# A change to a kernel

A Trainium2 kernel in raw Bass. Each change is traced through the code before it is run; then its result is given, and at the end why.

## The inputs

From the reference program:

~~~python
D_MODEL = 2048
BATCH = 1
SEQ = 256
DEPTH = 1
CTX_LEN = 256
GRID_W = 64
CHUNK = 128
EPS = 1e-6
ADA_CHUNKS = 6
R_HEADS = 8
R_DK = 64
R_DV = 128
R_QK = R_HEADS * R_DK
R_WIDTH = R_HEADS * R_DV
ROPE_BASE = 10000.0
M_HEADS = 4
M_DK = 128
M_DV = 256
M_QK = M_HEADS * M_DK
M_WIDTH = M_HEADS * M_DV
M_CONV = 3
M_N_GATES = 2 * 2 * M_HEADS
P_HEADS = 8
P_NKEYS = 128
P_EXPERTS = P_NKEYS * P_NKEYS
P_DQ = 256
P_TOPK = 16
P_BLOCK = 128
IN_SPLITS = (R_QK, R_QK, R_WIDTH, R_WIDTH, M_QK, M_QK, M_WIDTH, M_WIDTH, M_N_GATES, D_MODEL, D_MODEL)
IN_COLS = 2 * R_QK + 2 * R_WIDTH + 2 * M_QK + 2 * M_WIDTH + M_N_GATES + 2 * D_MODEL
N_MEM = 256
NEG = -1e30
POOL_WINDOWS = (2, 4, 8, 16)
POOL_GROUPS = 4
POOL_GW = D_MODEL // 8
POOL_W = POOL_GROUPS * POOL_GW
SWA_CONFIGS = ((128, 1), (512, 4), (2048, 16))
SWA_GROUPS = 3
SWA_HPG = 4
SWA_HEADS = SWA_GROUPS * SWA_HPG
HEAD_DIM = 128
SWA_QKV = SWA_HEADS * HEAD_DIM
SWA_OUT = SWA_HPG * HEAD_DIM
BLK = 128
GLA_HEADS = 4
def setup_inputs(seed=0):
    out = dict(first_inputs(seed))
    for name, value in second_inputs(seed + 1).items():
        if name != "x":
            out[name + "_2"] = value
    return out
def setup_inputs(seed=0):
    import zlib
    import numpy as np
    out = dict(_drawn_inputs(seed))
    spreads = {}
    factors = {}
    for name, (base, spread) in spreads.items():
        noise = np.random.default_rng([zlib.crc32(name.encode()), seed]).standard_normal(out[name].shape)
        drawn = base * np.exp(spread * noise) if base else spread * noise
        out[name] = jnp.asarray(drawn.astype(out[name].dtype))
    for name, factor in factors.items():
        out[name] = (out[name] * factor).astype(out[name].dtype)
    return out
~~~

## The kernel

This version passes the check below. Parts that the changes do not touch are left out, as marked.

~~~python
from contextlib import ExitStack
import numpy as np
import concourse.bass as bass
from concourse import mybir
F32 = mybir.dt.float32
F32R = mybir.dt.float32r
U32 = mybir.dt.uint32
ALU = mybir.AluOpType
ACT = mybir.ActivationFunctionType
AX = mybir.AxisListType.X
ds = bass.ds
P = 128
T = 256
TB = T // P
D = 2048
KB = D // P
# ... lines 17 to 22 left out
RQ, RK, RV, RG, MQ, MK, MV, MO, MG = 0, 512, 1024, 2048, 3072, 3584, 4096, 5120, 6144
GR, GM = 6160, 8208
N_GATES = 16
# ... lines 26 to 140 left out
def phase_modulation(nc, e):
    ring, ps = e.ring, e.ps
    with ExitStack() as ctx:
# ... lines 144 to 165 left out
        def _(sp):
# ... lines 167 to 169 left out
            ring.load_turn(sp, turn_of(e.io["w_in"][0], slice(RK, RK + CG)), ADA1)
# ... lines 171 to 228 left out
            dve.wait_ge(ada_ready, 1)
        @block.tensor
        def _(pe):
            pe.sem_inc(e.split.free, e.split.free_after(0))
            pe.wait_ge(rows_in, 160)
            pe.wait_ge(silu_done, 1)
            pe.transpose(ps[:, 6, 0:92], rows_b[:], e.ident[0:92, 0:92]).then_inc(rows_turned, 1)
            pe.transpose(ps[:, 7, 0:P], rows_a[:], e.ident[:]).then_inc(rows_turned, 1)
            pe.wait_ge(cols_ready, 1)
            for i in range(TILES):
                k, half = divmod(i, HALVES)
                ring.arrived(pe, i % SLOTS, i // SLOTS)
                for j in range(QUARTERS):
                    at = slice(j * TILE_M, (j + 1) * TILE_M)
                    mm = pe.matmul(ps[at, half], cond_wide[:, k], ring.tile[:, i % SLOTS, j], start=(k == 0), stop=(k == KB - 1),
                                   tile_position=(0, j * TILE_M))
                mm.then_inc(ring.used, 1)
                f = i - X_FROM
                if 0 <= f < KB:
                    if f == 0:
                        pe.wait_ge(xn_ready, 4)
                    if f >= 2:
                        pe.wait_ge(x_out, f - 1)
                    for j in range(4):
                        tr = pe.transpose(ps[:, 4 + f % 2, j * P:(j + 1) * P], normed[j][:, f * P:(f + 1) * P], e.ident[:])
                    tr.then_inc(x_turned, 1)
            for half in range(HALVES):
                pe.wait_ge(rows_out, half + 1)
                for i in range(CG // P):
                    tr = pe.transpose(ps[:, 6 + half, i * P:(i + 1) * P], cond_rows[:, half, i * P:(i + 1) * P], e.ident[:])
                tr.then_inc(cond_turned, 1)
    ring.turn += ADA1
def phase_projection(nc, e):
    ring, ps, io = e.ring, e.ps, e.io
    with ExitStack() as ctx:
        sem = phase_semaphores(nc, ctx)
        sb = lambda name, shape, dt=F32: ctx.enter_context(nc.sbuf_tensor(name, shape, dt))
        tb_done, cols_out, gates_in, gates_done = sem("tb_done"), sem("cols_out"), sem("gates_in"), sem("gates_done")
        split = e.split
        cond_tile = sb("cond_ring", [P, 4, TILE_K // 2, CG])
        w_gate = e.lat[:, 0, 0:KB * N_GATES].rearrange("p (k n) -> p k n", n=N_GATES)
        w_gate_split = sb("w_gate_split", [P, KB, 2, N_GATES], F32R)
        w_gate_hi, w_gate_lo = w_gate_split[:, :, 0], w_gate_split[:, :, 1]
        w_in, base = io["w_in"][0], ring.turn
        CHUNKS = ((RK, 0), (RV, 512), (RV + CG, 1024), (MK, 1536), (MV, 2048), (MV + CG, 2560), (MQ, None), (RQ, None))
        CONTEXT, GATES_AT = 6, 3
        QUARTERS = (8, 10, 10, 10, 10, 10, 6, 0)
        N = len(CHUNKS)
        BIAS_AT = CONTEXT * SLOTS + 4
        TILES = N * SLOTS
        width = [TB if at is None else 2 * TB for _, at in CHUNKS]
        first_out = [sum(width[:c]) for c in range(N)]
        first_quarter = [sum(QUARTERS[:c]) for c in range(N)]
        OUT_BANKS, SUM_BANK = 5, 7
        out_bank = lambda q: ps[:, 2 + q % OUT_BANKS]
        ADA1, ADA2 = 2 * D // CG, 4 * D // CG
        assert sum(QUARTERS) == ADA2 * SLOTS
        COND_SLOTS, PIECES, ACCS = 4, 2, 4
        SUM_GROUPS, SUM_M = 4, 32
        PIECE_K = TILE_K // PIECES
        BY_SCALAR = 2
        def quarters_of(m):
            c, t = divmod(m, SLOTS)
            start, count = first_quarter[c], QUARTERS[c]
            return range(start + count * t // SLOTS, start + count * (t + 1) // SLOTS)
        def sums_after(m):
            per = SLOTS * SUM_GROUPS
            return range(quarters_of(m - 1).start // per if m else 0, quarters_of(m).start // per)
        cond_acc = (e.lat[:, 0, 11 * CG:12 * CG], e.lat[:, 1, 11 * CG:12 * CG], e.lat[:, 1, 0:CG], sb("cond_acc", [P, CG])[:])
        ROWS_EACH = ADA2 // SUM_GROUPS
        pick = sb("cond_pick", [P, ROWS_EACH + SUM_M])
        cond_bias, cond_rows = e.lat[:, 0, RG:RG + CG], e.lat[:, 1, RG:RG + CG]
        group_rows = lambda j: slice(SUM_M * j, SUM_M * j + ROWS_EACH)
        bias_zero = sem("cond_bias_zero")
        gate_rows, gates_out, gates_turned = e.lat[0:2 * N_GATES, 0, 0:2 * T], sem("gates_out"), sem("gates_turned")
        cond_landed = [sem(f"cond_landed{s}") for s in range(COND_SLOTS)]
        cond_bias_in, cond_used, cond_summed, cond_done = sem("cond_bias_in"), sem("cond_used"), sem("cond_summed"), sem("cond_done")
        cond_ready, cond_stored, h_out, ctx_out = sem("cond_rows_ready"), sem("cond_stored"), sem("h1_out"), sem("ctx_h1_out")
        x_summed, x_ready, ctx_ready = sem("h1_summed"), sem("h1_ready"), sem("ctx_h1_ready")
        pick_ready, pick_zero, gate_hi_ready, gate_lo_ready = sem("pick_ready"), sem("pick_zero"), sem("gate_hi_ready"), sem("gate_lo_ready")
# ... lines 309 to 315 stand in the diff
            for m in range(TILES):
                c, t = divmod(m, SLOTS)
                for q in quarters_of(m):
                    g, s = divmod(q, SLOTS)
                    rows = k_tile(io["w_ada"][0], s, slice((g + ADA1) * CG, (g + ADA1 + 1) * CG))
                    for piece in range(PIECES * q, PIECES * (q + 1)):
                        at, first = piece % COND_SLOTS, piece % PIECES * PIECE_K
                        if piece >= COND_SLOTS:
                            sp.wait_ge(cond_used, piece - COND_SLOTS + 1)
                        sp.dma_start(cond_tile[:, at], rows[:, first:first + PIECE_K]).then_inc(cond_landed[at], 16)
                if m == BIAS_AT:
                    sp.wait_ge(bias_zero, 1)
                    for j in range(SUM_GROUPS):
                        sp.dma_start(cond_bias[group_rows(j)], rows_of_group(io["b_ada"][0, 2 * D:6 * D], j)).then_inc(cond_bias_in, 16)
                first = CHUNKS[c + 1][0] if c + 1 < N else GR
                ring.load(sp, t, k_tile(w_in, t, slice(first, first + CG)), base + c + 1)
            sp.wait_ge(cond_ready, 1)
            for j in range(SUM_GROUPS):
                sp.dma_start(rows_of_group(e.mod_rows[0], j), cond_rows[group_rows(j)]).then_inc(cond_stored, 16)
# ... lines 335 to 342 stand in the diff
                else:
                    act.wait_ge(x_summed, k - BY_SCALAR + 1)
                act.activation(e.hT_hi[:, k], e.hT[:, k], ACT.Identity, scale=e.scale1[:, k, 0:1], bias=e.ada[:, k, 0:1]).then_inc(h_out, 1)
            def modulate_ctx(k):
                scale, shift = e.scale1[:, k, 1:2], e.ada[:, k, 1:2]
                act.activation(e.ch_sum[k], e.chT[:, k], ACT.Identity, scale=scale, bias=shift)
                act.activation(e.chT_hi[:, k], e.chT[:, k], ACT.Identity, scale=scale, bias=shift).then_inc(ctx_out, 1)
            def modulate(first):
                for k in range(first, first + TILE_K, 2):
                    for half in (modulate_x, modulate_ctx):
                        half(k)
                        half(k + 1)
            def columns(c):
                first, at_context = CHUNKS[c]
                if c == N - 1:
                    act.wait_ge(cond_done, ADA2 // SUM_GROUPS)
                    act.wait_ge(gates_kept, 1)
                if c == CONTEXT:
                    act.wait_ge(gates_done, 1)
                for j in range(width[c]):
                    if j < width[c] - 1:
                        act.wait_ge(tb_done, sum(width[:c]) - c + j + 1)
                    else:
                        act.wait_ge(split.free, split.free_after((c + 1) * SLOTS))
# ... lines 367 to 372 stand in the diff
                    modulate((m + 1) * TILE_K)
                if m % SLOTS == 0 and m:
                    columns(m // SLOTS - 1)
                if m == SLOTS:
                    act.wait_ge(gates_in, 16)
                    act.activation(w_gate_hi, w_gate, ACT.Copy).then_inc(gate_hi_ready, 1)
            columns(N - 1)
        @block.gpsimd
        def _(pool):
            for m in range(TILES + 1):
                split.write_lo(pool, ring, (m % SLOTS, base + m // SLOTS), m)
                if m == 0:
                    pool.memset(pick[:], 0.0).then_inc(pick_zero, 1)
                    pool.wait_ge(pick_zero, 1)
                    pool.memset(pick[:, ROWS_EACH:ROWS_EACH + 1], 1.0).then_inc(pick_ready, 1)
                if m == SLOTS:
                    pool.wait_ge(gate_hi_ready, 1)
                    pool.tensor_tensor(w_gate_lo, w_gate, w_gate_hi, ALU.subtract).then_inc(gate_lo_ready, 1)
                if m == BIAS_AT - 1:
                    pool.wait_ge(split.free, split.free_after(CONTEXT * SLOTS))
                    pool.memset(cond_bias, 0.0).then_inc(bias_zero, 1)
        @block.tensor
        def _(pe):
            def lhs(k, j):
                if j < TB:
                    return e.h_split(k, j)
                cols = slice((j - TB) * P, (j - TB + 1) * P)
                return e.chT_hi[:, k, cols], e.chT_lo[k][:, cols]
            def dense(m):
                c, t = divmod(m, SLOTS)
                for h in range(2):
                    at = split.place(t, h)
                    if h == 0:
                        pe.wait_ge(split.first_ready, m + 1)
                    else:
                        pe.wait_ge(ring.used, (base + c) * SLOTS + t + 1)
                    for j in range(width[c]):
                        q = first_out[c] + j
                        if c == 0 and j in (0, TB):
                            pe.wait_ge(x_ready if j == 0 else ctx_ready, t * TILE_K + (h + 1) * split.HALF)
                        if t == 0 and h == 0 and q >= OUT_BANKS:
                            pe.wait_ge(cols_out, q - OUT_BANKS + 1)
                        for kk in range(split.HALF):
                            k = t * TILE_K + h * split.HALF + kk
                            (hi, lo), w_hi, w_lo = lhs(k, j), split.hi[:, at, kk], split.lo[:, at, kk]
                            pe.matmul(out_bank(q), hi, w_hi, start=(k == 0), stop=False, skip_group_check=True)
                            pe.matmul(out_bank(q), hi, w_lo, start=False, stop=False, skip_group_check=True)
                            mm = pe.matmul(out_bank(q), lo, w_hi, start=False, stop=(k == KB - 1), skip_group_check=True)
                        if j == width[c] - 1:
                            mm.then_inc(split.free, 1)
                        elif t == SLOTS - 1 and h == 1:
                            mm.then_inc(tb_done, 1)
            def gate_columns():
                pe.wait_ge(gate_lo_ready, 1)
                for j, (hi, lo) in enumerate(((lambda k: e.hT_hi[:, k], lambda k: e.hT_lo[:, :, k]), (lambda k: e.chT_hi[:, k], lambda k: e.chT_lo[k]))):
                    for k in range(KB):
                        pe.matmul(ps[0:2 * N_GATES, 1, j * T:(j + 1) * T], w_gate_split[:, k].rearrange("p a n -> p (a n)"), hi(k),
                                  start=(k == 0), stop=(k == KB - 1), skip_group_check=True)
                        mm = pe.matmul(ps[0:N_GATES, 1, j * T:(j + 1) * T], w_gate_hi[:, k], lo(k), start=False, stop=(k == KB - 1), skip_group_check=True)
                mm.then_inc(gates_done, 1)
            def turn_gates():
                pe.wait_ge(gates_out, 1)
                for j in range(2 * TB):
                    tr = pe.transpose(ps[:, 1, j * 2 * N_GATES:(j + 1) * 2 * N_GATES], gate_rows[:, j * P:(j + 1) * P], e.ident[0:2 * N_GATES, 0:2 * N_GATES])
                tr.then_inc(gates_turned, 1)
            for m in range(TILES):
                dense(m)
                if m == 0:
                    pe.wait_ge(pick_ready, 1)
                if m == CONTEXT * SLOTS - 1:
                    gate_columns()
                if m == CONTEXT * SLOTS + 2:
                    turn_gates()
                for r in sums_after(m):
                    pe.wait_ge(cond_summed, (r + 1) * SUM_GROUPS)
                    for j in range(SUM_GROUPS):
                        mm = pe.matmul(ps[SUM_M * j:SUM_M * (j + 1), 0], pick[:, ROWS_EACH - r:ROWS_EACH - r + SUM_M], cond_acc[j],
                                       start=(r == 0), stop=(r == ROWS_EACH - 1), skip_group_check=True, tile_position=(0, SUM_M * j))
                    mm.then_inc(cond_done, 1)
        @block.vector
        def _(dve):
            step = e.dve_step
            def sum_x(k):
                dve.tensor_scalar(x_sum(k), blocks(e.hT[:, k]), e.scale1[:, k, 0:1], e.ada[:, k, 0:1], ALU.mult, ALU.add).then_inc(x_summed, 1)
            def low_x(k):
                dve.wait_ge(h_out, k + 1)
                dve.tensor_tensor(x_lo(k), x_sum(k), blocks(e.hT_hi[:, k]), ALU.subtract).then_inc(x_ready, 1)
            def low_ctx(k):
                dve.wait_ge(ctx_out, k + 1)
                dve.tensor_tensor(e.chT_lo[k], e.ch_sum[k], e.chT_hi[:, k], ALU.subtract).then_inc(ctx_ready, 1)
            def quarter(q):
                g, s = divmod(q, SLOTS)
                so_far = ps[:, SUM_BANK]
                for piece in range(PIECES * q, PIECES * (q + 1)):
                    at = piece % COND_SLOTS
                    dve.wait_ge(cond_landed[at], (piece // COND_SLOTS + 1) * 16)
                    for kk in range(PIECE_K):
                        k = s * TILE_K + piece % PIECES * PIECE_K + kk
                        if k == KB - 1 and g >= ACCS:
                            dve.wait_ge(cond_done, g // SUM_GROUPS)
                        if k == 0:
                            x = dve.tensor_scalar(so_far, cond_tile[:, at, kk], e.cT[:, k, 0:1], None, ALU.mult)
                        else:
                            x = dve.scalar_tensor_tensor(so_far if k < KB - 1 else cond_acc[g % ACCS], cond_tile[:, at, kk], e.cT[:, k, 0:1], so_far,
                                                         ALU.mult, ALU.add)
                        if kk < PIECE_K - 1:
                            step(x)
                    x.then_inc(cond_used, 1)
# ... lines 481 to 491 stand in the diff
                if k % TILE_K == TILE_K - 1:
                    quarter(k // TILE_K)
            for q in range(KB // TILE_K, ADA2 * SLOTS):
                if q == first_quarter[CONTEXT] + GATES_AT:
                    dve.wait_ge(gates_done, 1)
                    dve.tensor_copy(gate_rows, ps[0:2 * N_GATES, 1]).then_inc(gates_out, 1)
                quarter(q)
            dve.wait_ge(gates_turned, 1)
            dve.wait_ge(e.gate_bias_in, 16)
            both = ps[:, 1, 0:8 * N_GATES].rearrange("p (j a g) -> p j a g", j=4, a=2)
            step(dve.tensor_tensor(e.gates[:], both[:, :, 0], e.gate_bias[:].unsqueeze(1).to_broadcast([P, 4, N_GATES]), ALU.add))
            dve.tensor_tensor(e.gates[:], both[:, :, 1], e.gates[:], ALU.add).then_inc(gates_kept, 1)
            dve.wait_ge(cond_done, ADA2 // SUM_GROUPS)
            dve.wait_ge(cond_bias_in, 16 * SUM_GROUPS)
            dve.tensor_tensor(cond_rows, ps[:, 0], cond_bias, ALU.add).then_inc(cond_ready, 1)
    ring.turn += N
    e.split_tiles += N * SLOTS
def load_tiles(sp, ring, sources, turn, skip=0):
    for n, src in enumerate(sources):
        if n >= skip:
            ring.load(sp, n % SLOTS, src, turn + n // SLOTS)
def pieces_of(first, count, turn):
    return [(n % SLOTS, turn + n // SLOTS) for n in range(first, first + count)]
def used_after(tiles, turn):
    return turn * SLOTS + tiles
class WeightSplit:
    HALF = TILE_K // 2
    def __init__(self, nc, ctx, sem, name):
        self.hi, self.lo = (ctx.enter_context(nc.sbuf_tensor(f"{name}_{part}", [P, 4, self.HALF, CG], F32R)) for part in ("hi", "lo"))
        self.hi_ready, self.first_ready, self.free = sem(f"{name}_hi_ready"), sem(f"{name}_first_ready"), sem(f"{name}_free")
    def place(self, slot, h):
        return (2 * slot + h) % 4
    def free_after(self, tiles):
        return tiles * 2 + 4
    def write_hi(self, act, ring, piece, m):
        slot, turn = piece
        ring.arrived(act, slot, turn)
        for h in range(2):
            act.wait_ge(self.free, m * 2 + (h + 1))
            act.activation(self.hi[:, self.place(slot, h)], ring.tile[:, slot, h * self.HALF:(h + 1) * self.HALF], ACT.Copy).then_inc(self.hi_ready, 1)
    def write_lo(self, pool, ring, piece, m, halves=(0, 1)):
        slot, _ = piece
        for h in halves:
            at = self.place(slot, h)
            pool.wait_ge(self.hi_ready, m * 2 + (h + 1))
            pool.tensor_tensor(self.lo[:, at], ring.tile[:, slot, h * self.HALF:(h + 1) * self.HALF], self.hi[:, at],
                               ALU.subtract).then_inc(ring.used if h else self.first_ready, 1)
def gemm_split(pe, ring, split, pieces, m, lhs, banks, wait_free, tb_done):
    n = len(pieces) * TILE_K
    for t, (slot, turn) in enumerate(pieces):
        for h in range(2):
            at = split.place(slot, h)
            if h == 0:
                pe.wait_ge(split.first_ready, m + (t + 1))
            else:
                pe.wait_ge(ring.used, turn * SLOTS + (slot + 1))
            for tb, out in enumerate(banks):
                if t == 0 and h == 0:
                    wait_free(tb)
                for kk in range(split.HALF):
                    k = t * TILE_K + h * split.HALF + kk
                    (hi, lo), w_hi, w_lo = lhs(k, tb), split.hi[:, at, kk], split.lo[:, at, kk]
                    pe.matmul(out, hi, w_hi, start=(k == 0), stop=False)
                    pe.matmul(out, hi, w_lo, start=False, stop=False)
                    mm = pe.matmul(out, lo, w_hi, start=False, stop=(k == n - 1))
                if tb == len(banks) - 1:
                    mm.then_inc(split.free, 1)
                elif t == len(pieces) - 1 and h == 1:
                    mm.then_inc(tb_done, 1)
def bank_blocks(e, bank):
    return e.ps[:, bank].rearrange("p (a b t) -> p a b t", a=2, b=TB)
def log_sigmoid_on_vector(dve, step, sems, use, z, u, w, out):
    neg_abs, exp_done, one_plus, ln_done = sems
    dve.scalar_tensor_tensor(u, z, -1.0, z, ALU.mult, ALU.min).then_inc(neg_abs, 1)
    dve.wait_ge(exp_done, use)
    dve.tensor_scalar(w, u, 1.0, None, ALU.add).then_inc(one_plus, 1)
    dve.wait_ge(ln_done, use)
    step(dve.scalar_tensor_tensor(u, w, -1.0, u, ALU.add, ALU.subtract))
    step(dve.reciprocal(w, w))
    step(dve.tensor_tensor(u, u, w, ALU.mult))
# ... lines 572 to 579 left out
def phase_first_block(nc, e):
    ring, ps, io, lat, cxt = e.ring, e.ps, e.io, e.lat, e.cxt
    with ExitStack() as ctx:
# ... lines 583 to 588 left out
        base, w_in = ring.turn, io["w_in"][0]
# ... lines 590 to 626 left out
        J, R, H = 2 * TB, 2 * M_HEADS, M_HEADS
# ... lines 628 to 689 left out
        def sources(c):
            if c < Y0:
                return turn_of(w_in[:, COLS[c]:COLS[c] + CG], slice(0, CG))
# ... lines 693 to 699 left out
        def _(sp):
            sp.dma_start(rz, io["ret_decay"][0].rearrange("a h -> (a h)").partition_broadcast(P)).then_inc(tables, 16)
# ... lines 702 to 706 left out
            for c in range(1, N + 1):
# ... lines 708 to 712 left out
                if c == M_GATED // SLOTS + 2:
                    sp.wait_ge(y_ready, 1)
                    for n in range(N_OUT):
                        sp.dma_start(gt1(n), e.mod_rows[0, n * CG:(n + 1) * CG].partition_broadcast(P)).then_inc(late_in, 16)
                        sp.dma_start(x_again(n), tokens_of(io["x"][0])[:, :, n * CG:(n + 1) * CG]).then_inc(late_in, 16)
                if c == W0 + 1:
                    sp.wait_ge(m_turned, FILLS)
                    for n in range(N_OUT):
                        cols = slice(n * CG, (n + 1) * CG)
                        sp.dma_start(scale2(n), e.mod_rows[0, 2 * D:3 * D][cols].partition_broadcast(P)).then_inc(early_in, 16)
                        sp.dma_start(g2(n), io["norm2_g"][0, cols].partition_broadcast(P)).then_inc(early_in, 16)
                    for j in range(2):
                        sp.dma_start(early_keys(j), io["peer_keys"][0].rearrange("h a k d -> k (h a) d")[:, j * HP // 2:(j + 1) * HP // 2]).then_inc(early_in, 16)
                        sp.dma_start(early_shift(j), e.mod_rows[0, D + j * D // 2:D + (j + 1) * D // 2].partition_broadcast(P)).then_inc(early_in, 16)
# ... lines 727 to 731 left out
        def _(pe):
# ... lines 733 to 864 left out
            def numerator(n):
# ... lines 866 to 870 left out
                for tb in range(TB):
                    blocks = [j for j in range(J) if j >= TB or j == tb or (j > tb) == (d == 1)]
                    for i, j in enumerate(blocks):
                        begin, end = i == 0, i == len(blocks) - 1
# ... lines 875 to 1296 left out
def phase_peer(nc, e):
    ring, ps, io, TOP = e.ring, e.ps, e.io, PEER_TOP
    with ExitStack() as ctx:
# ... lines 1300 to 1379 left out
        def _(sp):
            sp.wait_ge(h2_ready, TB * H_FILLS)
            sp.dma_start(gt2_first, e.mod_rows[0, 3 * D:4 * D].partition_broadcast(P)).then_inc(gt2_first_in, 16)
# ... lines 1383 to 1392 left out
            sp.dma_start(g_pre, io["g_pre_2"][0].partition_broadcast(P)).then_inc(g_pre_in, 16)
            sp.wait_ge(lists_read, ROUTES)
            sp.dma_start(gt2, e.mod_rows[0, 3 * D:4 * D].partition_broadcast(P)).then_inc(tail_in, 16)
            sp.dma_start(final_g, io["final_g"].partition_broadcast(P)).then_inc(tail_in, 16)
# ... lines 1397 to 1681 left out
        def _(dve):
# ... lines 1683 to 1734 left out
            def copy_lo(tb, f):
# ... lines 1736 to 1739 left out
                dve.tensor_tensor(e.hT_lo[:, tb, 4 * f:4 * f + 4], ps[:, fill % 2].rearrange("p (a t) -> p a t", a=4),
# ... lines 1741 to 1823 left out
def phase_second_projection(nc, e):
    ring, ps, io, p2 = e.ring, e.ps, e.io, e.p2
    with ExitStack() as ctx:
        sem = phase_semaphores(nc, ctx)
        sb = lambda name, shape, dt=F32: ctx.enter_context(nc.sbuf_tensor(name, shape, dt))
        split, base, w_in = e.split2, ring.turn, io["w_in_2"][0]
# ... lines 1830 to 1891 left out
        def _(sp):
# ... lines 1893 to 1895 left out
            sp.dma_start(w_lr, w_in[:, C_LR:MEMQ].rearrange("(k p) n -> p k n", p=P)).then_inc(lr_in, 16)
# ... lines 1897 to 1899 left out
            sp.dma_start(gain, io["g_gla_2"][0].partition_broadcast(P)).then_inc(gla_in, 16)
            for c in range(1, N):
                load_tiles(sp, ring, turn_of(w_in[:, CHUNKS[c]:CHUNKS[c] + CG], slice(0, CG)), base + c)
# ... lines 1903 to 1906 left out
                if c == LSE_AT // SLOTS + 1:
# ... lines 1908 to 1910 left out
                    for a in range(2):
                        sp.dma_start(p2[:, a, SK:SK + 4 * W].rearrange("p (g d) -> p g d", d=W),
                                     io["w_pool_2"][0, 2 * a:2 * a + 2].rearrange("g (b c) d -> c (g b) d", c=P)).then_inc(pool_in, 16)
                        sp.dma_start(p2[:, a, SV + G * T:SV + G * T + 2 * W], io["pool_scale_2"][0, a * 2 * W:(a + 1) * 2 * W].partition_broadcast(P)).then_inc(pool_in, 16)
            load_tiles(sp, ring, turn_of(w_in, slice(G_LOGIT, G_LOGIT + CG)), base + N)
# ... lines 1916 to 1922 left out
        def _(pe):
# ... lines 1924 to 1976 left out
            def low_rank():
                pe.wait_ge(lr_lo_ready, 1)
                for k in range(KB):
                    hi, lo = e.hT_hi[:, k], e.hT_lo[:, :, k]
# ... lines 1981 to 2321 left out
def phase_second_merge(nc, e):
    ring, ps, io, p2 = e.ring, e.ps, e.io, e.p2
    with ExitStack() as ctx:
# ... lines 2325 to 2336 left out
        w_in = io["w_in_2"][0]
# ... lines 2338 to 2340 left out
        for q in range(Q):
            n, b = divmod(q, N_BRANCH)
            w, first, blocks = branches[b]
            cols = slice(n * CG, (n + 1) * CG)
            table += [(2 * q, t, KB // TILE_K, t * TILE_K) for t in range(KB // TILE_K)]
            table += [(2 * q + 1, t, blocks // TILE_K, first + t * TILE_K) for t in range(blocks // TILE_K)]
            sources += [k_tile(w_in[:, G_LOGIT + b * D:G_LOGIT + (b + 1) * D], t, cols) for t in range(KB // TILE_K)]
            sources += [k_tile(w, t, cols) for t in range(blocks // TILE_K)]
# ... lines 2349 to 2377 left out
        def lo_of(fill):
# ... lines 2379 to 2381 left out
            return e.hT_lo[:, :, 2 * f:2 * f + 2].rearrange("p b a t -> p a b t")
        block = ctx.enter_context(nc.Block())
        @block.sync
        def _(sp):
            def load_bias(n):
                for j in range(2):
                    sp.dma_start(bias_two(n, j).rearrange("p (b n) -> p b n", b=2),
                                 io["b_merge_2"][0][2 * j:2 * j + 2, n * CG:(n + 1) * CG].partition_broadcast(P)).then_inc(b_in[n % 2], 16)
            sp.wait_ge(last_gated, 1)
            load_bias(0)
            for m in range(SLOTS, ALL):
                ring.load(sp, m % SLOTS, sources[m], base + m // SLOTS)
                if m == 16:
                    sp.wait_ge(turned, FILLS_Y)
                    load_bias(1)
                    sp.dma_start(g_post, io["g_post_2"][0].rearrange("(a n) -> a n", a=2).partition_broadcast(P)).then_inc(post_in, 16)
# ... lines 2398 to 2572 left out
def build(nc, io, out):
    with ExitStack() as ctx:
# ... lines 2575 to 2578 left out
        e.io, e.out = io, out
        e.ps = ctx.enter_context(nc.psum_tensor("banks", [P, 8, CG], F32))
# ... lines 2581 to 2589 left out
        e.gates, e.gate_bias = sb("gates", [P, 2 * TB, N_GATES]), sb("gate_bias", [P, N_GATES])
        e.hT_hi, e.hT_lo = rounded("h_T_hi", [P, KB, T], hT_at), rounded("h_T_lo", [P, TB, KB, P], x_at)
        e.h_split = lambda k, tb: (e.hT_hi[:, k, tb * P:(tb + 1) * P], e.hT_lo[:, tb, k])
# ... lines 2593 to 2599 left out
        e.gate_bias_in = sem("gate_bias_in")
        pad_to_line(nc, ctx, "pad_stages")
        with ExitStack() as block1:
            sb1 = lambda name, shape: block1.enter_context(nc.sbuf_tensor(name, shape, F32))
            lat_at = next_place(nc)
            e.lat = sb1("lat_cols", [P, TB, MG])
            e.cxt = sb1("ctx_cols", [P, TB, 3072])
            e.lat_split = rounded("lat_split", [P, TB, MG], lat_at)
# ... lines 2608 to 2629 left out
INPUTS = ["x", "c", "ctx", "c_ctx", "w_ada", "b_ada", "norm1_g", "w_in", "ret_decay", "m_conv", "m_gate_bias", "w_ret_out",
# ... lines 2631 to 2639 left out
    io = {
        name: nc.dram_tensor(name, a.shape, mybir.dt.from_np(a.dtype), kind="ExternalInput").ap() for name, a in arrays.items()}
# ... lines 2642 to 2645 left out
~~~

## The check

Each version is built for the chip and then run in the instruction-level simulator with its race detector on. The run must end, and the outputs must be finite and agree with the reference within bounds. A version can fail by a data race, a semaphore race, a deadlock, NaN or inf, wrong values, a read of memory that it has not written, or a refusal by the build. The simulator fills memory that was never written with NaN and refuses most reads of bytes that still belong to an earlier tile. The race detector takes semaphore waits and drains, with what follows from them, as order. Queue order serves between TensorE's matmuls and transposes, except in the row-tile case below; on another engine it does not order a compute instruction's write after an earlier compute instruction's read, whatever the distance. It also counts as data races, when nothing orders them, two engines on one PSUM bank and 32-partition quadrant, reads included; two matmuls from different row tiles of one tiling mode into one bank and quadrant; and two Pool instructions in which different Q7 cores both read or both write the same 16 partitions, the cores being counted from each operand's start partition. A wait on an engine's compute instruction covers its earlier compute instructions. Most reads of SBUF or PSUM bytes last written under another tensor's name are refused, padding included.

## Change 1, to the kernel above

~~~diff
--- before.py
+++ after.py
@@ -309,7 +309,7 @@
         gates_kept = sem("gates_kept")
         rows_of_group = lambda ap, j: ap.rearrange("(r j n) -> j r n", n=CG, j=SUM_GROUPS)[j]
         blocks = lambda ap: ap.rearrange("p (b t) -> p b t", b=TB)
-        x_lo, x_sum = (lambda k: e.hT_lo[:, :, k]), (lambda k: e.x[:, :, k * P:(k + 1) * P])
+        x_lo, x_sum = (lambda k: e.hT_lo[:, :, k]), (lambda k: blocks(ps[:, k, 0:T]) if k < BY_SCALAR else e.x[:, :, k * P:(k + 1) * P])
         block = ctx.enter_context(nc.Block())
         @block.sync
         def _(sp):
@@ -335,8 +335,6 @@
             sp.wait_ge(cond_stored, 16 * SUM_GROUPS)
         @block.scalar
         def _(act):
-            act.dma_start(e.gate_bias[:], io["m_gate_bias"][0].rearrange("a b c -> (a b c)").partition_broadcast(P)).then_inc(e.gate_bias_in, 16)
-            act.dma_start(w_gate, w_in[:, MG:MG + N_GATES].rearrange("(k p) n -> p k n", p=P)).then_inc(gates_in, 16)
             def modulate_x(k):
                 if k < BY_SCALAR:
                     act.activation(x_sum(k), blocks(e.hT[:, k]), ACT.Identity, scale=e.scale1[:, k, 0:1], bias=e.ada[:, k, 0:1])
@@ -367,6 +365,8 @@
                     dst = e.lat[:, j, first:first + CG] if j < TB else e.cxt[:, j - TB, at_context:at_context + CG]
                     act.activation(dst, out_bank(first_out[c] + j), ACT.Copy).then_inc(cols_out, 1)
             modulate(0)
+            act.dma_start(e.gate_bias[:], io["m_gate_bias"][0].rearrange("a b c -> (a b c)").partition_broadcast(P)).then_inc(e.gate_bias_in, 16)
+            act.dma_start(w_gate, w_in[:, MG:MG + N_GATES].rearrange("(k p) n -> p k n", p=P)).then_inc(gates_in, 16)
             for m in range(TILES):
                 split.write_hi(act, ring, ((m + 1) % SLOTS, base + (m + 1) // SLOTS), m + 1)
                 if m + 1 < SLOTS:
@@ -481,11 +481,10 @@
                     dve.wait_ge(cond_used, piece + 1)
                 if s == SLOTS - 1:
                     dve.sem_inc(cond_summed, 1)
-            sum_x(BY_SCALAR)
             for k in range(KB):
                 low_x(k)
                 if k % 2:
-                    for n in range(k + 2, min(k + 4, KB)):
+                    for n in range(k + 1, min(k + 3, KB)):
                         sum_x(n)
                     low_ctx(k - 1)
                     low_ctx(k)
~~~

### Trace

1. The hunks, in the diff's order.
 - Hunk 1: `x_sum(k)` for k = 0, 1 moves from `e.x` to `blocks(ps[:, k, 0:T])`, i.e. PSUM banks 0 and 1, 256 fp32 columns.
 - Hunks 2 and 3: the scalar queue's two DMAs (`e.gate_bias`, `w_gate` = `e.lat[:, 0, 0:256]`; semaphores `gate_bias_in`, `gates_in`) move from the block's start to after `modulate(0)`.
 - Hunk 4: the vector engine drops the leading `sum_x(BY_SCALAR)`, and the loop range becomes k+1 to min(k+3, KB). It touches `x_summed`, `e.x`, `e.hT`.

2. Legality of the new operands. The scalar write is `act.activation(x_sum(k), blocks(e.hT[:, k]), ...)`, out [128, 2, 128] fp32 at column 0 of one bank, 1 KiB of its 2 KiB. The Trainium skill's PSUM page allows ScalarE 4-byte writes. The vector read is `dve.tensor_tensor(x_lo(k), x_sum(k), blocks(e.hT_hi[:, k]), ALU.subtract)`: one PSUM input and one SBUF input, where that page allows at most one from PSUM. All operands start at partition 0. `sum_x` runs only for k >= 2, so it still writes `e.x`.

3. Is the PSUM value complete before the vector read? The scalar engine issues x_sum(0), then the `e.hT_hi[:, 0]` activation with `.then_inc(h_out, 1)`. `low_x(0)` does `dve.wait_ge(h_out, k + 1)`, value 1. A wait on an engine's compute instruction covers its earlier compute instructions, so bank 0 is written. For k = 1 the value is 2 and covers bank 1. While the vector engine reads bank 0 the scalar engine may be writing bank 1, which is a different bank.

4. Who else uses banks 0 and 1 in this phase? `out_bank` is 2 + q % 5, so banks 2 to 6; `SUM_BANK` is 7. Bank 0 belongs to the `cond_acc` matmuls in `sums_after`, bank 1 to `gate_columns` and `turn_gates`.
 - Bank 0: PE first passes `dense(0)`, which at j = 0 waits `x_ready` for t * TILE_K + (h + 1) * split.HALF. With TILE_K 4 and HALF 2 (four tiles of four over KB = 16) that is 2, then 4. Value 2 means low_x(0) and low_x(1) finished, and these had waited for the scalar writes. Every later PE access to bank 0 or 1 therefore follows both new accesses.
 - Bank 1: m = 23 comes after the same wait, and also after `gate_lo_ready`.
 - The vector engine's own later reads of banks 0 and 1 follow `cond_done`, `gates_done` or `gates_turned`.

5. Do the stale values harm the matmuls? Bank 0 opens with `start=(r == 0)` in each of the four quadrants, and bank 1 with `start=(k == 0)`. By the PSUM page a first matmul overwrites, and scalar writes do not touch the written bits. The 256 leftover columns do not enter any sum.

6. The new vector schedule by hand.
 - First: low_x(0), low_x(1), sum_x(2), sum_x(3), low_ctx(0), low_ctx(1), low_x(2), low_x(3), sum_x(4), sum_x(5), low_ctx(2), low_ctx(3), quarter(0).
 - Middle, k = 7: n = 8, 9, then quarter(1).
 - Last: k = 13 gives 14, 15; k = 15 gives an empty range. Values 2 to 15 each occur once, 14 increments in order.

7. Can the later sum_x(2) lock the two engines? The scalar order is x0, x1, c0, c1, x2, x3, c2, c3. x0 and x1 need nothing from the vector engine; low_x(1) needs h_out 2; sum_x(2) then gives x_summed 1 for x2, and sum_x(3) gives 2 for x3. For x4, x_summed 3 comes from sum_x(4), before quarter(0). For x6, value 5 comes from sum_x(6) after low_x(5), needing h_out 6, already issued by x5. x15 needs 14, which is the total. quarter(0) waits only for pieces 0 and 1, which the sync queue loads without a `cond_used` wait. No cycle forms.

8. Is `e.hT[:, n]` overwritten before sum_x(n) reads it? The scalar write waits for `x_summed` k - 1, which is sum_x(k) itself. low_x(k) waits for `h_out`, which follows that wait, so its read of `e.x` is ordered too. For k < 2 the low part now overlays `e.x` places that nothing printed reads later in this phase. The scalar pair reading `e.hT[:, 0]` and writing `e.hT_hi[:, 0]` keeps its addresses and order; the line defining `hT_at` is left out.

9. The moved DMAs. `act.wait_ge(gates_in, 16)` stands at m == SLOTS, later on the same queue. `gate_bias_in` is awaited by the vector engine near its end. Does another writer reach `e.lat[:, 0, 0:256]` in between? `cond_acc[2]` is row 1, columns(0) starts at 512, `gate_rows` follows `gates_done`, and columns(7) comes last. The bytes are free, and the DMAs need only modulate(0), which step 7 shows ends.

10. Weighing. No fault was found. The riskiest new access is the scalar write and vector read of banks 0 and 1, closed by `dve.wait_ge(h_out, k + 1)` on one side and by PE's `x_ready` wait on the other. The forecast is a pass.

Verdict before the run: it passes the check (chance of passing: 92 in 100).

### Result

The version passed the check. It also gave the right result on a Trainium2 chip.

## Why change 1 passed

A near version failed with a data race:

~~~text
PsumBankConflict: PSUM bank conflict (core 0): DVE READ(banks) and the earlier Activation WRITE(banks) both use PSUM bank 1, partitions 0-31, and nothing orders them: the earlier instruction is Activation instruction #55 and engine DVE is only synchronized with Activation instructions through #54.
Prior Instruction I-921 : ACT Activation out=[dt.float32@banks_set+768:[[4096, 128], [1, 256]]] in=[dt.float32@h_T_set+256:[[4096, 128], [1, 256]], dt.float32@modulation_cols_set+2:[[64, 128], [1, 1]], dt.float32@modulation_scale_set+2:[[32, 128], [1, 1]], 0] func=ActivationFunctionType.Identity 
[cut]
~~~

From that version to this one:

~~~diff
--- before.py
+++ after.py
@@ -310,5 +310,5 @@
         rows_of_group = lambda ap, j: ap.rearrange("(r j n) -> j r n", n=CG, j=SUM_GROUPS)[j]
         blocks = lambda ap: ap.rearrange("p (b t) -> p b t", b=TB)
-        x_lo, x_sum = (lambda k: e.hT_lo[:, :, k]), (lambda k: blocks(ps[:, 1, k * T:(k + 1) * T]) if k < BY_SCALAR else e.x[:, :, k * P:(k + 1) * P])
+        x_lo, x_sum = (lambda k: e.hT_lo[:, :, k]), (lambda k: blocks(ps[:, k, 0:T]) if k < BY_SCALAR else e.x[:, :, k * P:(k + 1) * P])
         block = ctx.enter_context(nc.Block())
         @block.sync
~~~

The change holds because the two vector reads and the two scalar writes use one bank each: `blocks(ps[:, k, 0:T]) if k < BY_SCALAR` puts k = 0 in bank 0 and k = 1 in bank 1. `low_x(0)` does `dve.wait_ge(h_out, k + 1)`, value 1, which covers the scalar engine only through the `e.hT_hi[:, 0]` activation and so the earlier write of `x_sum(0)`. The scalar engine's write of `x_sum(1)` comes next and may run during that read.

The near version had `ps[:, 1, k * T:(k + 1) * T]`: different columns, but both in bank 1. Its message shows this pair: the Activation write at `banks_set+768`, which is 512 + 256, so bank 1 from column 256 (k = 1), Activation instruction #55, against a DVE read in bank 1 synchronized only through #54.

The deciding rule is in the check and on the skill's PSUM page: two engines must not access one bank and 32-partition quadrant at the same time, reads included and whatever the columns.

Towards TensorE, the `x_ready` wait in `dense(0)`, value 2 at its first half, orders every later use of banks 0 and 1 after both new reads.

The trace in hindsight. The forecast was right. Step 3 decided it: value 1 covers bank 0 only, and the concurrent scalar write is in "a different bank". Step 4 closed the TensorE side through `x_ready`.

Recounted: `sum_x` runs for 2 to 15, 14 increments; x15 waits for 15 - 2 + 1 = 14; `dense(0)` waits for 2, then 4. These agree with the trace.

Step 8 is incomplete, not shown false: the placement behind `hT_at` and `x_at` is left out, as it partly says. Its doubt about overlays is settled by the pass for the checker, and the reported chip run gave the right result.

To carry over. When a scratch value passed between ScalarE and VectorE moves into PSUM, check for each wait which write it leaves still running, and that this write is in another bank or quadrant than the read, not merely in other columns.
